# A change to a kernel

A Trainium2 kernel in raw Bass. Each change is traced through the code before it is run; then its result is given, and at the end why.

## The inputs

From the reference program:

~~~python
D_MODEL = 1024
BATCH = 1
SEQ = 128
DEPTH = 2
DEC_BATCH = 1
DEC_SEQ = 512
PAST_LEN = 128
GRID_W = 64
EPS = 1e-6
ML_HEADS = 4
ML_DIM = 64
ML_WIDTH = ML_HEADS * ML_DIM
ML_CHUNK = 128
CM_GROUPS = 4
CM_DIM = 64
CM_WIDTH = CM_GROUPS * CM_DIM
CM_CHUNK = 128
MLA_HEADS = 8
MLA_NOPE = 64
MLA_ROPE = 32
MLA_V = 64
MLA_Q_RANK = 256
MLA_KV_RANK = 256
MLA_WIDTH = MLA_HEADS * MLA_V
MLA_QBLOCK = 128
ROPE_AXIS = MLA_ROPE // 2
ROPE_THETA = 10000.0
MIX_WIDTH = ML_WIDTH + CM_WIDTH + MLA_WIDTH
IN_SPLITS = (ML_WIDTH, ML_WIDTH, ML_WIDTH, ML_WIDTH, ML_HEADS, ML_HEADS, ML_HEADS, ML_HEADS, CM_WIDTH, CM_WIDTH, MLA_Q_RANK, MLA_KV_RANK, MLA_ROPE)
IN_COLS = 4 * ML_WIDTH + 4 * ML_HEADS + 2 * CM_WIDTH + MLA_Q_RANK + MLA_KV_RANK + MLA_ROPE
PEER_HEADS = 8
PEER_NKEYS = 128
PEER_EXPERTS = PEER_NKEYS * PEER_NKEYS
PEER_DKEY = 256
PEER_TOPK = 16
PEER_TOKBLOCK = 128
kernel_name = 'hybrid_mlstm_sgu_mla_peer_diffusion_step'
~~~

The reference program's inputs, by name, type and shape:

~~~text
x_prompt: float32 [1, 128, 1024]
x_sample: float32 [1, 512, 1024]
c: float32 [1, 1024]
cache_mla_ckv: float32 [1, 2, 128, 256]
cache_mla_krope: float32 [1, 2, 128, 32]
state_mlstm_C: float32 [1, 2, 2, 4, 64, 64]
state_mlstm_n: float32 [1, 2, 2, 4, 64]
state_mlstm_m: float32 [1, 2, 2, 4]
c_ctx: float32 [1024]
norm1_g: float32 [2, 1024]
ada_w: float32 [2, 1024, 6144]
ada_b: float32 [2, 6144]
w_in: float32 [2, 1024, 2096]
mlstm_gate_b: float32 [2, 16]
cm_norm_g: float32 [2, 256]
cm_ws: float32 [2, 4, 128, 128]
cm_b: float32 [2, 4, 128]
mla_q_norm_g: float32 [2, 256]
mla_w_uq: float32 [2, 256, 768]
mla_kv_norm_g: float32 [2, 256]
mla_w_ukv: float32 [2, 256, 1024]
w_out: float32 [2, 1024, 1024]
norm2_g: float32 [2, 1024]
peer_w_q: float32 [2, 1024, 2048]
peer_subkeys: float32 [2, 2, 128, 128]
peer_u: float32 [2, 16384, 1024]
peer_v: float32 [2, 16384, 1024]
final_g: float32 [1024]
~~~

## The kernel

This version passes the check below. Parts that the changes do not touch are left out, as marked.

~~~python
import math
from contextlib import ExitStack
import numpy as np
import concourse.bass as bass
from concourse import mybir
F32 = mybir.dt.float32
F32R = mybir.dt.float32r
BF16 = mybir.dt.bfloat16
U32 = mybir.dt.uint32
ALU = mybir.AluOpType
ACT = mybir.ActivationFunctionType
AX = mybir.AxisListType
P = 128
D = 1024
KD = D // P
DEPTH = 2
NT = 5
T = NT * P
# ... lines 19 to 27 left out
RH = 8
TOP = 16
SLOTS = RH * TOP
NKEYS = 128
# ... lines 32 to 35 left out
GB = 64
HOTS = 4
HALF = T // 2
GT = 2
TG = GT * P
TD = T - TG
NB = TD // GB
RING = 8
ROWS_AT = 5
PER = 4
BODY = 8
BODIES = NKEYS // BODY
EXPERTS = NKEYS * NKEYS
# ... lines 49 to 54 left out
class Counts:
    def __init__(self, nc):
        self.nc = nc
        self.sems = []
        self.cleared = []
    def sem(self, name):
        if self.cleared:
            return self.cleared.pop()
        s = self.nc.alloc_semaphore(name)
        self.sems.append(s)
        return s
# ... lines 66 to 72 left out
def build_program(nc, a, o):
    K = Counts(nc)
# ... lines 75 to 83 left out
    rstd = sb("rstd", [P, 16])
    ss = sb("ss", [P, 16])
    eps_col = sb("eps_col", [P, 1])
    one_col = sb("one_col", [P, 1])
    ps = ctx.enter_context(nc.psum_tensor("ps", [P, 8, 512], F32))
    g_dram = nc.dram_tensor("g_dram", [2, 2, D], F32, kind="Internal").ap()
    c_dram = nc.dram_tensor("c_dram", [2, D], F32, kind="Internal").ap()
    gates_dram = nc.dram_tensor("gates_dram", [NB, P, NKEYS * GB], F32, kind="Internal").ap()
    def normalise(act, dve, pe, which, n, first=lambda: None, between=lambda t: None):
        sh, sc = 2 * which, 2 * which + 1
        xn, places = n["x_n"], n["places"]
        if act is not None:
            def high(t):
                act.wait_ge(n["ta"], t + 1)
                act.wait_ge(n["td"], t + 1)
                act.activation(n["hi"](t), n["whole"](t), ACT.Copy).then_inc(n["hs"], 1)
            act.activation(rstd[:, 0:NT], ss[:, 0:NT], ACT.Sqrt, bias=eps_col[:, 0:1], scale=1.0 / D).then_inc(n["rt"], 1)
            first()
            for t in range(NT):
                c = 0 if t == 0 else 1
                act.wait_ge(n["tp"], t + 1)
                if t >= places:
                    act.wait_ge(n["ls"], t - places + 1)
                for k in range(4):
# ... lines 108 to 117 stand in the diff
            link(dve.reciprocal(rstd[:, 0:NT], rstd[:, 0:NT]))
            def scaled(t):
                if t >= 2:
                    dve.wait_ge(n["tp"], t - 1)
                dve.tensor_scalar(xn[:, t % 2, :], x[:, t, :], rstd[:, t:t + 1], None,
                                  ALU.mult).then_inc(n["xn"], 1)
            def low(t):
                dve.wait_ge(n["hs"], t + 1)
                dve.tensor_tensor(n["lo"](t), n["whole"](t), n["hi"](t), ALU.subtract).then_inc(n["ls"], 1)
            scaled(0)
            for t in range(NT):
# ... lines 129 to 134 stand in the diff
                for k in range(4):
                    ins = dve.tensor_scalar(n["whole"](t)[:, 4 + k, :], ps[:, 5 + 2 * (t % 2), k * P:(k + 1) * P],
# ... lines 137 to 143 stand in the diff
            for t in range(NT):
                pe.wait_ge(n["xn"], t + 1)
                if t >= 2:
                    pe.wait_ge(n["ta"], t - 1)
                    pe.wait_ge(n["td"], t - 1)
                for k in range(KD):
                    ins = pe.transpose(ps[:, 4 + 2 * (t % 2) + k // 4, (k % 4) * P:(k % 4 + 1) * P],
                                       xn[:, t % 2, k * P:(k + 1) * P], ident[:, :])
                ins.then_inc(n["tp"], 1)
    def squares(act, sem, done, t, junk):
        act.activation(junk, x[:, t, :], ACT.Square, accum_out=ss[:, t:t + 1]).then_inc(sem, 1)
        act.wait_ge(sem, done + 1)
# ... lines 156 to 163 left out
    def modulate(dve, m, rows, ring, junk, j, first=0):
        n = 2 * (j - first)
        for v in range(2):
            if n + v >= len(junk):
                dve.wait_ge(m["used"], n + v - len(junk) + 1)
            dve.tensor_tensor_reduce(junk[(n + v) % len(junk)], ring[(j - first) % len(ring)], rows[:, v, :], 1.0, 0.0,
                                     ALU.mult, ALU.add, column(j, v)).then_inc(m["used"], 1)
    def finish_modulation(dve, link, which, norm):
        shift, scale = modT[:, 2 * which, :, :], modT[:, 2 * which + 1, :, :]
        at = 4 if which == 0 else 2
# ... lines 174 to 184 stand in the diff
    def layer(l):
        project(l)
        mix_and_retrieve(l)
        gate_matrices(l)
        experts(l)
    def place(at, *tensors):
        with ExitStack() as stack:
            if at:
                sb(f"below_{tensors[0][0]}", [P, at // 4], stack=stack)
            placed = [sb(name, shape, dt, stack) for name, shape, dt in tensors]
# ... lines 195 to 210 left out
    w_hi, w_lo, normT, mod_ring = place(
        117760, ("w_hi", [P, 2, KD, 256], F32R), ("w_lo", [P, 2, KD, 256], F32R),
        ("normT", [P, 2, KD], F32), ("mod_ring", [P, MOD_SLOTS, D], F32))
    w_odd, w_even = place(163520, ("w_odd", [P, KD, 256], F32), ("w_even", [P, KD, 256], F32))
    w_raw = [w_even[:, :, :], w_odd[:, :, :]]
# ... lines 216 to 225 left out
    hd_hi, hd_lo, slots, h2rows, chosen, gates, base = place(
        0, ("hd_hi", [P, KD, TD], F32R), ("hd_lo", [P, KD, TD], F32R), ("slots", [P, 3, TD], F32), ("h2rows", [P, GT, D], F32),
        ("chosen", [P, GT, SLOTS], U32), ("gates", [P, GT, SLOTS], F32), ("base", [P, 1], F32))
    skT, y_gated = place(24576, ("skT", [P, 2, NKEYS], F32), ("y_gated", [P, 2, 256], F32))
# ... lines 230 to 236 left out
    hot, = place(55840, ("hot", [P, TOP, 2 * NT, SLOTS], BF16))
    pqT, topv, topf, best, pos, gsum = place(
        96800, ("pqT", [P, 2, T], F32), ("topv", [P, NT, RH, 2, TOP], F32), ("topf", [P, 2, NT, TOP, RH], BF16),
        ("best", [P, NT, RH, TOP], F32), ("pos", [P, NT, SLOTS], U32), ("gsum", [P, 2, NT, RH], F32))
    topi, rest1, rest, cand = place(
        115040, ("topi", [P, NT, RH, 2, TOP], U32), ("rest1", [P, NT, NKEYS], F32), ("rest", [P, NT, NCAND], F32),
        ("cand", [P, 2, NT, NCAND], F32))
    pos12, posw, posf, shares = place(
        126560, ("pos12", [P, 2, NT, SLOTS], U32), ("posw", [P, 4, NT, SLOTS], BF16), ("posf", [P, 2, NT, SLOTS], BF16),
        ("shares", [P, NT - GT, SLOTS], F32))
    picked_rows, u_raw = place(39456, ("picked_rows", [P, RING, D], F32), ("u_raw", [P, 4, KD, P], F32))
    gmat, = place(88608, ("gmat", [P, 2, NKEYS, GB], F32))
    stage, hot1, hot2 = place(154656, ("stage", [P, 3, 2 * GB], F32), ("hot1", [P, HOTS, 4, NKEYS], F32),
                              ("hot2", [P, HOTS, 4, NKEYS], F32))
    iota, = place(178720, ("iota", [P, NKEYS], F32))
    v_first, = place(24576, ("v_first", [P, D], F32))
    y, v_rest = place(88608, ("y", [P, GT, D], F32), ("v_rest", [P, 3, D], F32))
    gt, v_hi, v_lo, a_hi, a_lo, dots, dots_now, u_hi = place(
        121376, ("gt", [P, 2, NB, 4, GB], F32), ("v_hi", [P, 2, D], F32R), ("v_lo", [P, 2, D], F32R),
        ("a_hi", [P, 4, TD], F32R), ("a_lo", [P, 4, TD], F32R), ("dots", [P, GT, SLOTS], F32),
        ("dots_now", [P, GT, BODY * PER // GT], F32), ("u_hi", [P, 2, KD, P], F32R))
# ... lines 258 to 272 left out
    FIRST = (0, 1, 2, 4, 8, 12, 2 * KD)
    first_mod = dict(slot=[K.sem(f"first_slot{i}") for i in range(len(FIRST) - 1)], used=K.sem("first_used"))
    with nc.Block() as block:
        @block.sync
        def _(sp):
            sp.dma_start(c_rows[:, :, :], a["c"].partition_broadcast(P)).then_inc(c_load0, 16)
            for i in range(len(FIRST) - 1):
                lo, hi = FIRST[i], FIRST[i + 1]
                sp.dma_start(first_ring[:, lo:hi, :], a["ada"][DEPTH - 1, 4 * KD + lo:4 * KD + hi].rearrange("j p d -> p j d")
# ... lines 282 to 288 left out
            sp.dma_start(w_raw[0], a["w_first"][DEPTH - 1]).then_inc(load, 16)
# ... lines 290 to 294 left out
        def _(dve):
            link = chain_of(dve, first_chain)
            dve.memset(eps_col[:, :], EPS).then_inc(pre, 1)
            dve.memset(one_col[:, :], 1.0).then_inc(pre, 1)
# ... lines 299 to 309 left out
        def _(act):
# ... lines 311 to 315 left out
    clear_counts(K.sems)
    K.cleared = list(K.sems)
# ... lines 318 to 322 left out
    w_split = K.sem("w_split")
    a_load = K.sem("a_load")
    g_load = K.sem("g_load")
# ... lines 326 to 331 left out
    n1 = dict(tp=K.sem("n1_psum"), ta=K.sem("n1_act"), td=K.sem("n1_dve"), rt=K.sem("n1_root"),
              xn=K.sem("n1_xn"), x_n=xn, hs=K.sem("n1_hi_ready"), ls=K.sem("n1_lo_ready"), hi=lambda t: n1_hi[:, :, t * P:(t + 1) * P], lo=lambda t: n1_lo[:, :, t * P:(t + 1) * P],
# ... lines 334 to 337 left out
    def project(l):
        def done(c):
            return NT * (c + 1) if c < CMQ else NT * CMQ + 4 * (c - CMQ + 1)
        with nc.Block() as block:
            @block.sync
            def _(sp):
# ... lines 344 to 347 left out
                def load_w(c):
                    if c >= 2:
                        sp.wait_ge(w_split, c - 1)
                    sp.dma_start(w_raw[c % 2], a["w_in"][l, c]).then_inc(w_slot[c % 2], 16)
# ... lines 352 to 365 left out
                sp.dma_start(gate2[:, :, :], g_dram[1].partition_broadcast(P)).then_inc(g_load, 16)
            @block.tensor
            def _(pe):
# ... lines 369 to 380 left out
                for c in range(9):
# ... lines 382 to 385 left out
                    pe.wait_ge(w_split, c + 1)
                    if c < CMQ:
                        for t in range(NT):
# ... lines 389 to 391 left out
                            product(P, 256, c, lambda k, hw: (n1_hi, n1_lo)[hw[0]][:, k, t * P:(t + 1) * P],
                                    lambda k, hw: (w_hi, w_lo)[hw[1]][:, c % 2, k, :])
                    else:
                        wide = P if c == CMQ else QK
                        for b in range(2):
                            for half in range(2):
                                product(wide, HALF, c, lambda k, hw: (w_hi, w_lo)[hw[1]][:, c % 2, k, b * wide:(b + 1) * wide],
                                        lambda k, hw: (n1_hi, n1_lo)[hw[0]][:, k, half * HALF:(half + 1) * HALF])
            @block.scalar
            def _(act):
                def high_w(c):
                    if c >= 1:
                        act.wait_ge(w_slot[c % 2], 16 * ((c + 1) // 2))
                    if c >= 2:
                        act.wait_ge(proj_psum, done(c - 2))
                        act.wait_ge(w_split, c - 1)
                    act.activation(w_hi[:, c % 2, :, :], w_raw[c % 2], ACT.Copy).then_inc(w_high, 1)
# ... lines 409 to 415 left out
                for c in range(9):
# ... lines 417 to 431 left out
                            at = 3 * i + (CV, CQ, CKV).index(c)
                            act.activation(square_junk[:, :], pj(i, c), ACT.Square, accum_out=ss[:, at:at + 1]).then_inc(sq15, 1)
                            squared += 1
                            act.wait_ge(sq15, squared)
                    if c + 2 < 9:
                        high_w(c + 2)
                    if c == CKV:
                        act.activation(rstd[:, 0:15], ss[:, 0:15], ACT.Sqrt, bias=eps_col[:, 0:1], scale=1.0 / 256).then_inc(root15, 1)
                        act.activation(proj_a[:, :, 1, :], proj_a[:, :, 1, :], ACT.Sigmoid).then_inc(sig_done, 1)
            @block.gpsimd
# ... lines 442 to 449 stand in the diff
                normalise(None, dve, None, 0, dict(n1, link=link))
                ring = [mod_ring[:, i, :] for i in range(MOD_SLOTS)]
                junk = [mod_junk[:, :], xn[:, 1, :]]
                def part(j):
                    dve.wait_ge(mod["slot"][j % MOD_SLOTS], 16 * (j // MOD_SLOTS + 1))
                    modulate(dve, mod, c_rows, ring, junk, j)
                    if j in LOW_W:
                        c = LOW_W.index(j) + 2
                        dve.wait_ge(w_high, c + 1)
                        dve.wait_ge(w_split, c)
                        dve.tensor_tensor(w_lo[:, c % 2, :, :], w_raw[c % 2], w_hi[:, c % 2, :, :],
                                          ALU.subtract).then_inc(w_split, 1)
# ... lines 462 to 480 left out
    before_mixers = list(K.sems)
# ... lines 482 to 486 left out
    b_chain = K.sem("b_chain")
# ... lines 488 to 511 left out
    mixer_sems = [s for s in K.sems if s not in before_mixers]
# ... lines 513 to 543 left out
    def mix_and_retrieve(l):
# ... lines 545 to 560 left out
        with nc.Block() as block:
            @block.sync
            def _(sp):
# ... lines 564 to 608 left out
            def _(pe):
# ... lines 610 to 615 left out
                for _ in range(5):
# ... lines 617 to 729 left out
                def scores(n):
                    h, t = units[n]
                    lo, hi, _ = keys(t)
# ... lines 733 to 738 left out
                    mid = min(hi, lo + 512)
                    ins = pe.matmul(ps[:, b, 0:mid - lo], q, kT[0:QK, h, lo:mid], start=True, stop=True)
                    if hi > mid:
                        ins = pe.matmul(ps[:, b + 1, 0:hi - mid], q, kT[0:QK, h, mid:hi], start=True, stop=True)
                    ins.then_inc(s_psum, 1)
                def filler():
                    for _ in range(2):
# ... lines 746 to 833 left out
                def normed_turn(t):
                    b = 2 * (t % 2)
                    pe.wait_ge(n2_xn, t + 1)
                    if t >= GT:
                        pe.wait_ge(rows_back, min(t - GT + 1, GT))
# ... lines 839 to 851 left out
                def query(j, half):
                    b = 4 + 2 * (j % 2) + half
                    pe.wait_ge(wq_split, j + 1)
                    if j < 2:
                        pe.wait_ge(hi_ready, (GT, NT)[half])
                        pe.wait_ge(lo_ready, (GT, NT)[half])
# ... lines 858 to 860 left out
                    for k in range(KD):
                        for m, (wl, hl) in enumerate(PASSES):
                            ins = pe.matmul(ps[:, b, 0:(TG, TD)[half]], (wq_hi, wq_lo)[wl][:, j % 2, k, :], h_part(hl, half)[:, k, :],
# ... lines 864 to 898 left out
                for r in range(TOP):
                    pe.wait_ge(hot_times, r + 1)
                    for half in range(2):
                        for t in range(GT, NT):
                            ins = pe.matmul(ps[:, half, (t - GT) * P:(t - GT + 1) * P], hot[:, r, half * NT + t, :], units2[:, 1, :],
                                            start=(r == 0 and t == GT), stop=(r == TOP - 1 and t == NT - 1))
                        ins = pe.matmul(ps[:, 3, 0:TG], units2[:, half, :], hot[:, r, half * NT:half * NT + GT, :],
                                        start=(r == 0 and half == 0), stop=(r == TOP - 1 and half == 1))
                    if r == TOP // 2:
                        pe.wait_ge(gate_done, 1)
                        for t in range(NT - GT):
# ... lines 910 to 913 left out
            def _(act):
# ... lines 915 to 925 left out
                act.activation(dec[:, 0, 0:1], one_col[:, :], ACT.Exp)
# ... lines 927 to 956 left out
                def exponentials(n):
                    h, t = units[n]
                    lo, hi, _ = keys(t)
# ... lines 960 to 963 left out
                    act.activation(prob[:, n % 2, 0:hi - lo],
                                   ps[:, b:b + 2, :].rearrange("p a b -> p (a b)")[:, 0:hi - lo], ACT.Exp,
# ... lines 966 to 999 left out
                def root(t):
# ... lines 1001 to 1005 left out
                    act.activation(rstd[:, t:t + 1], ss[:, t:t + 1], ACT.Sqrt, bias=eps_col[:, 0:1], scale=1.0 / D).then_inc(n2_root, 1)
                def modulated(t):
                    c = 0 if t == 0 else 1
                    act.wait_ge(n2_psum, t + 1)
                    if t >= 2:
                        act.wait_ge(lo_ready, t - 1)
                        act.wait_ge(rows_psum, min(t - 1, GT))
# ... lines 1013 to 1016 left out
                def high(t):
                    act.wait_ge(n2_act, t + 1)
                    act.wait_ge(n2_dve, t + 1)
                    act.activation(h_tile(0, t), whole2(t), ACT.Copy).then_inc(hi_ready, 1)
# ... lines 1021 to 1034 left out
                high(0)
                modulated(1)
                high(1)
# ... lines 1038 to 1042 left out
                high(2)
                root(4)
                modulated(3)
                high(3)
                modulated(4)
                high(4)
# ... lines 1049 to 1055 left out
                for n, (j, half) in enumerate(queries):
# ... lines 1057 to 1063 left out
                    act.activation(pqT[:, j % 2, half * TG:TG + half * TD], ps[:, 4 + 2 * (j % 2) + half, 0:(TG, TD)[half]],
# ... lines 1065 to 1067 left out
                        if j % 2 == 1 and j >= 9:
                            gate_exps((j - 9) // 2)
                for j in range(2 * RH - 3, 2 * RH):
                    rank_keys(j)
                for h in range(RH - 4, RH):
                    gate_exps(h)
                act.wait_ge(shares_psum, 1)
                act.activation(slots[:, 2, :], ps[:, 2, 0:TD], ACT.Copy)
                act.wait_ge(picked, 1)
                act.activation(slots[:, 0, :], ps[:, 0, 0:TD], ACT.Copy)
                act.activation(slots[:, 1, :], ps[:, 1, 0:TD], ACT.Copy)
            @block.gpsimd
            def _(pool):
                def low_wout(c):
                    pool.wait_ge(wout_high, c + 1)
                    pool.tensor_tensor(wout_lo[:, c % 2, :, :], wout[c % 2], wout_hi[:, c % 2, :, :],
                                       ALU.subtract).then_inc(wout_split, 1)
                def low_wq(j):
                    pool.wait_ge(wq_high, j + 1)
                    pool.tensor_tensor(wq_lo[:, j % 2, :, :], wq[:, j % 3, :, :], wq_hi[:, j % 2, :, :],
                                       ALU.subtract).then_inc(wq_split, 1)
                low_wout(0)
                low_wout(1)
                low_wq(0)
                low_wq(1)
                low_wout(2)
# ... lines 1094 to 1096 left out
                def below_best(h):
                    pool.wait_ge(pairs_done, h + 1)
                    plink(pool.tensor_copy(gsum[:, 0, :, h:h + 1], best[:, :, h, 0:1]))
                    pool.tensor_tensor(best[:, :, h, :], best[:, :, h, :], gsum[:, 0, :, h:h + 1].to_broadcast([P, NT, TOP]),
                                       ALU.subtract).then_inc(gate_in, 1)
# ... lines 1102 to 1115 left out
                pool.tensor_tensor(gates[:, :, :].rearrange("p t (s h) -> p t h s", h=RH), best[:, 0:GT, :, :],
                                   col(gsum[:, 1, 0:GT, :], TOP), ALU.mult)
                pool.tensor_tensor(shares[:, :, :].rearrange("p t (s h) -> p t h s", h=RH), best[:, GT:NT, :, :],
                                   col(gsum[:, 1, GT:NT, :], TOP), ALU.mult).then_inc(gate_done, 1)
            @block.vector
            def _(dve):
# ... lines 1122 to 1140 left out
                link(dve.reciprocal(rstd[:, 0:15], rstd[:, 0:15]))
                for t in range(NT):
                    for i, c in enumerate((CV, CQ, CKV)):
                        ins = dve.scalar_tensor_tensor(pj(t, c), pj(t, c), rstd[:, 3 * t + i:3 * t + i + 1],
# ... lines 1145 to 1147 left out
                link(dve.scalar_tensor_tensor(r_f[:, :], r_f[:, :], 0.0, r_e[:, :], ALU.min, ALU.subtract))
                fwd, bwd_rows = slice(0, H), slice(32, 32 + H)
                for lo, hi in ((0, P), (P, T)):
                    dve.tensor_tensor_scan(r_b[fwd, lo:hi], one_col[fwd, :].to_broadcast([H, hi - lo]), r_f[fwd, lo:hi], 0.0, ALU.mult, ALU.add)
                    rv = slice(hi - 1, lo - 1 if lo else None, -1)
                    link(dve.tensor_tensor_scan(r_b[bwd_rows, rv], one_col[bwd_rows, :].to_broadcast([H, hi - lo]), r_f[bwd_rows, rv], 0.0,
                                                ALU.mult, ALU.add))
                link(dve.tensor_tensor(rowq[:, R_A, :], r_i[:, :], r_b[:, :], ALU.subtract))
                for lo, hi in ((0, P), (P, T)):
                    rv = slice(hi - 1, lo - 1 if lo else None, -1)
                    dve.tensor_tensor_scan(r_u[fwd, lo:hi], rowq[fwd, R_A, lo:hi], rowq[fwd, R_A, lo:hi],
                                           m0[fwd, 0:1] if lo else 0.0, ALU.max, ALU.max)
                    link(dve.tensor_tensor_scan(r_u[bwd_rows, rv], rowq[bwd_rows, R_A, rv], rowq[bwd_rows, R_A, rv],
                                                m0[bwd_rows, 0:1] if lo else 0.0, ALU.max, ALU.max))
# ... lines 1162 to 1171 left out
                dve.tensor_tensor(tiles(rowq[:, R_WK, :]), tiles(rowq[:, R_A, :]), col(r_end[:, :], P), ALU.subtract)
                dve.tensor_tensor(tiles(rowq[:, R_WIN, :]), col(r_prev[:, :], P), tiles(r_u[:, :]), ALU.subtract)
                dve.scalar_tensor_tensor(rowq[:, R_EM, :], r_b[:, :], -1.0, r_u[:, :], ALU.mult, ALU.subtract)
                link(dve.tensor_tensor(r_dec[:, :], r_prev[:, :], r_end[:, :], ALU.subtract))
# ... lines 1176 to 1245 left out
                def maxima(n):
                    h, t = units[n]
                    lo, hi, _ = keys(t)
# ... lines 1249 to 1252 left out
                    link(dve.tensor_reduce(amax[:, n % 4, 0:1],
                                           ps[:, b:b + 2, :].rearrange("p a b -> p (a b)")[:, 0:hi - lo], AX.X, ALU.max))
# ... lines 1255 to 1303 left out
                for t in range(NT):
                    dve.wait_ge(mt_high, t + 1)
                    dve.tensor_tensor(mix_lo[:, :, t * P:(t + 1) * P], turned_mix(t), mix_hi[:, :, t * P:(t + 1) * P],
                                      ALU.subtract).then_inc(mt_low, 1)
# ... lines 1308 to 1315 left out
                def scaled(t):
                    dve.wait_ge(n2_root, t + 1)
                    link(dve.reciprocal(rstd[:, t:t + 1], rstd[:, t:t + 1]))
                    dve.tensor_scalar(xn2[:, t % 2, :], x[:, t, :], rstd[:, t:t + 1], None, ALU.mult).then_inc(n2_xn, 1)
                def modulated(t):
                    c = 0 if t == 0 else 1
                    dve.wait_ge(n2_psum, t + 1)
                    if t >= 2:
                        dve.wait_ge(lo_ready, t - 1)
                        dve.wait_ge(rows_psum, min(t - 1, GT))
# ... lines 1326 to 1329 left out
                def low(t):
                    dve.wait_ge(hi_ready, t + 1)
                    dve.tensor_tensor(h_tile(1, t), whole2(t), h_tile(0, t), ALU.subtract).then_inc(lo_ready, 1)
# ... lines 1333 to 1339 left out
                low(0)
                modulated(1)
                mixed_in(17)
                low(1)
# ... lines 1344 to 1350 left out
                low(2)
                modulated(3)
                scaled(4)
                low(3)
                modulated(4)
                low(4)
# ... lines 1357 to 1410 left out
                link(dve.tensor_tensor(j_at, whole, start, ALU.subtract))
# ... lines 1412 to 1426 left out
                dve.tensor_scalar(chosen[:, :, :], ps[:, 3, 0:TG].rearrange("p (t s) -> p t s", t=GT), base[:, 0:1], None, ALU.add)
    def h_part(hl, g):
        return ((hg_hi, hg_lo) if g == 0 else (hd_hi, hd_lo))[hl]
    def h_tile(hl, t):
        if t < GT:
            return h_part(hl, 0)[:, :, t * P:(t + 1) * P]
        return h_part(hl, 1)[:, :, (t - GT) * P:(t - GT + 1) * P]
# ... lines 1434 to 1471 left out
    u_in = [K.sem(f"u_in{i}") for i in range(4)]
    row_in = [K.sem(f"row_in{i}") for i in range(RING)]
    staged = K.sem("staged")
    hots_ready = K.sem("hots_ready")
    hots_pool = K.sem("hots_pool")
    hots_act = K.sem("hots_act")
    far = K.sem("far")
    pool_quads = K.sem("pool_quads")
    hots_used = K.sem("hots_used")
# ... lines 1481 to 1486 stand in the diff
                                bass.IndirectOffsetOnAxis(ap=chosen[:, m % GT, m // GT:m // GT + 1], axis=0)
                                ).then_inc(row_in[n % RING], 16)
    def gate_matrices(l):
        quads = GB // 4
        turns = NB // 2
        with nc.Block() as block:
            @block.sync
            def _(sp):
                for j in range(4):
                    sp.dma_start(u_raw[:, j, :, :], a["u"][l, j]).then_inc(u_in[j], 16)
                def store(i, b):
                    sp.wait_ge(gm_taken, i * (2 * quads) + (b + 1) * quads + 8)
                    if b == 1 and isinstance(i, int):
                        sp.wait_ge(gm_stored[0], 16 * turns + 16)
                        sp.wait_ge(staged, turns + 1)
                        for q in range(2):
                            blocks = slice(4 * q, 4 * q + 4)
                            sp.dma_start(gt[:, q, 0:NB - 1, :, :].rearrange("p b k t -> p b (k t)"),
                                         gates_dram[0:NB - 1, :, 4 * q * GB:4 * (q + 1) * GB].rearrange("b p n -> p b n")
# ... lines 1506 to 1511 stand in the diff
                    store(i, 1)
                store(turns - 1, 0)
                store(turns - 1, 1)
            @block.vector
            def _(dve):
                dve.wait_ge(e_load, 16)
                dve.sem_inc(staged, 1)
                with dve.Fori(0, turns) as i:
                    dve.tensor_copy(stage[:, :, :], slots[:, :, bass.ds(i * (2 * GB), 2 * GB)]).then_inc(staged, 1)
                    dve.wait_ge(staged, i + 2)
                    for q in range(2 * quads):
                        s = q % HOTS
                        dve.wait_ge(hots_used, i * (2 * quads) + q + 1)
                        for r in range(4):
                            n = q * 4 + r
                            if r == 0:
                                dve.tensor_scalar(hot2[:, s, r, :], iota[:, :], stage[:, 1, n:n + 1], None, ALU.is_equal)
                            ins = dve.tensor_scalar(hot1[:, s, r, :], iota[:, :], stage[:, 0, n:n + 1], stage[:, 2, n:n + 1],
                                                    ALU.is_equal, ALU.mult)
                        ins.then_inc(hots_ready, 1)
                    dve.wait_ge(hots_ready, i * (2 * quads) + 2 * quads)
                    dve.wait_ge(hots_pool, i * (2 * quads) + 2 * quads)
                    dve.wait_ge(hots_act, i * (2 * quads) + 2 * quads)
            @block.gpsimd
            def _(pool):
                for s in mixer_sems:
                    pool.sem_clear(s)
                pool.wait_ge(e_load, 16)
                with pool.Fori(0, turns) as i:
                    pool.wait_ge(staged, i + 2)
                    for q in range(2 * quads):
                        pool.wait_ge(hots_used, i * (2 * quads) + q + 1)
                        pool.sem_inc(pool_quads, 1)
                        for r in range(1, 3):
# ... lines 1546 to 1551 stand in the diff
                with pe.Fori(0, turns) as i:
                    for q in range(2 * quads):
                        s = q % HOTS
                        pe.wait_ge(hots_ready, i * (2 * quads) + q + 1)
                        pe.wait_ge(hots_pool, i * (2 * quads) + q + 1)
                        pe.wait_ge(hots_act, i * (2 * quads) + q + 1)
                        pe.wait_ge(gm_taken, i * (2 * quads) + q + 1)
# ... lines 1559 to 1564 stand in the diff
                act.sem_inc(gm_stored[0], 16)
                act.sem_inc(gm_stored[1], 16)
                act.wait_ge(e_load, 16)
                with act.Fori(0, turns) as i:
                    def gather(n):
                        b, q = n // quads, n % quads
                        if q == 0:
                            act.wait_ge(gm_stored[b], i * 16 + 16)
                        act.wait_ge(hots_used, i * (2 * quads) + n + 1 + HOTS)
                        act.activation(gmat[:, 1 - b, :, q * 4:(q + 1) * 4], ps[:, n % 8, :].rearrange("p (t k) -> p k t", t=4),
                                       ACT.Copy).then_inc(gm_taken, 1)
                    act.wait_ge(staged, i + 2)
                    for q in range(2 * quads):
                        row = hot2[:, q % HOTS, 3, :]
                        act.wait_ge(hots_used, i * (2 * quads) + q + 1)
                        act.activation(row, iota[:, :], ACT.Square, bias=stage[:, 1, q * 4 + 3:q * 4 + 4], scale=-1.0).then_inc(far, 1)
                        if q >= 2:
                            gather(q - 2)
                        act.wait_ge(far, i * (2 * quads) + q + 1)
                        act.activation(row, row, ACT.Relu, bias=one_col[:, 0:1], scale=-1.0).then_inc(hots_act, 1)
                    gather(2 * quads - 2)
                    gather(2 * quads - 1)
    K.cleared = list(mixer_sems)
# ... lines 1588 to 1598 left out
    out_psum = K.sem("out_psum")
    row_used = K.sem("row_used")
    dots_done = K.sem("dots_done")
    dots_act = K.sem("dots_act")
    weights_now = K.sem("weights_now")
    f_chain = K.sem("f_chain")
    x_done = K.sem("x_done")
    f_squares = K.sem("f_squares")
    out_tile = K.sem("out_tile")
    w_first = K.sem("w_first")
# ... lines 1609 to 1614 stand in the diff
        return v_first[:, :] if b % 4 == 0 else v_rest[:, b % 4 - 1, :]
    def experts(l):
        with nc.Block() as block:
            @block.sync
            def _(sp):
                def load_u(g, b):
                    sp.wait_ge(u_split, g * BODY + b - 3)
                    sp.dma_start(u_raw[:, b % 4, :, :], a["u"][l, g * BODY + b]).then_inc(u_in[b % 4], 16)
                def load_v(g, b):
                    if b >= 4 or not isinstance(g, int):
                        sp.wait_ge(v_split, g * BODY + b - 3)
                    sp.dma_start(v_raw(b), a["v"][l, g * BODY + b]).then_inc(v_in[b % 4], 16)
                def load_g(g, q):
                    sp.wait_ge(gated, g * BODY + 4 * q - 4)
                    sp.dma_start(gt[:, q % 2, :, :, :].rearrange("p b k t -> p b (k t)"),
                                 gates_dram[:, :, bass.ds((g * BODY + 4 * q) * GB, 4 * GB)].rearrange("b p n -> p b n")
                                 ).then_inc(g_in[q % 2], 16)
                def body(g, last=False):
                    for b in range(BODY):
                        if not last or b < 4:
                            load_u(g, b + 4)
# ... lines 1636 to 1644 stand in the diff
                sp.wait_ge(hid_psum, NKEYS + 2)
                sp.dma_start(w_raw[0], a["w_first"][l]).then_inc(w_first, 16)
                sp.wait_ge(w_first, 16)
            @block.tensor
            def _(pe):
                pe.sem_inc(hid_psum, 2)
                pe.sem_inc(out_psum, 4)
                def hidden(g, b):
                    pe.wait_ge(u_split, g * BODY + b + 1)
                    if not isinstance(g, int) or g * BODY + b >= 2:
                        pe.wait_ge(a_ready, g * BODY + b - 1)
                    for k in range(KD):
                        for n, (wl, hl) in enumerate(PASSES):
                            ins = pe.matmul(ps[:, b % 2, 0:TD], (u_hi, u_lo)[wl][:, b % 2, k, :], (hd_hi, hd_lo)[hl][:, k, :],
                                            start=(k == 0 and n == 0), stop=(k == KD - 1 and n == 2))
                    ins.then_inc(hid_psum, 1)
                def outputs(g, b, first=False, last=False):
                    pe.wait_ge(v_split, g * BODY + b + 1)
                    pe.wait_ge(a_ready, g * BODY + b + 1)
                    for t in range(NT - GT):
                        for n, (al, vl) in enumerate(PASSES):
                            for half in range(2):
                                ins = pe.matmul(ps[:, 2 + 2 * t + half, :], (a_hi, a_lo)[al][:, b % 4, t * P:(t + 1) * P],
                                                (v_hi, v_lo)[vl][:, b % 2, half * 512:(half + 1) * 512],
                                                start=(first and n == 0), stop=(last and n == 2))
                        if last:
                            ins.then_inc(out_tile, 1)
                    if not last:
                        ins.then_inc(out_psum, 1)
                def body(g, first=False, last=False):
                    for b in range(BODY):
# ... lines 1676 to 1681 stand in the diff
                with pe.Fori(1, BODIES - 1) as i:
                    body(i)
                body(BODIES - 1, last=True)
            @block.scalar
            def _(act):
                def high_u(g, b):
                    act.wait_ge(u_in[b % 4], g * 32 + b // 4 * 16 + 16)
                    act.wait_ge(hid_psum, g * BODY + b + 1)
                    act.activation(u_hi[:, b % 2, :, :], u_raw[:, b % 4, :, :], ACT.Copy).then_inc(u_high, 1)
                def high_v(g, b):
# ... lines 1692 to 1694 left out
                def body(g, last=False):
                    for b in range(BODY):
                        act.wait_ge(hid_psum, g * BODY + b + 3)
                        act.activation(ps[:, b % 2, 0:TD], ps[:, b % 2, 0:TD], ACT.Gelu_apprx_tanh).then_inc(hid_act, 1)
                        if not last or b < BODY - 2:
                            high_u(g, b + 2)
                        act.wait_ge(gated, g * BODY + b + 1)
                        act.wait_ge(out_psum, g * BODY + b + 1)
                        act.activation(a_hi[:, b % 4, :], ps[:, b % 2, 0:TD], ACT.Copy).then_inc(a_high, 1)
                        high_v(g, b)
                high_u(0, 0)
                high_u(0, 1)
                with act.Fori(0, DOT_BODIES) as i:
                    body(i)
                act.wait_ge(dots_done, DOT_BODIES)
                act.activation(dots[:, :, :], dots[:, :, :], ACT.Gelu_apprx_tanh).then_inc(dots_act, 1)
# ... lines 1711 to 1722 stand in the diff
                        pool.wait_ge(row_used, n - RING + 1)
# ... lines 1724 to 1729 stand in the diff
                def low_u(g, b):
                    dve.wait_ge(u_high, g * BODY + b + 1)
                    dve.tensor_tensor(u_lo[:, b % 2, :, :], u_raw[:, b % 4, :, :], u_hi[:, b % 2, :, :],
                                      ALU.subtract).then_inc(u_split, 1)
                low_u(0, 0)
                low_u(0, 1)
                dve.wait_ge(g_own, 32)
                def gate(g, b):
                    dve.wait_ge(g_in[b // 4], g * 16 + 16)
                    dve.wait_ge(hid_act, g * BODY + b + 1)
                    at = ps[:, b % 2, 0:TD].rearrange("p (b t) -> p b t", t=GB)
                    dve.tensor_tensor(at, at, gt[:, b // 4, :, b % 4, :], ALU.mult).then_inc(gated, 1)
                def low_a(g, b):
                    dve.wait_ge(a_high, g * BODY + b + 1)
                    dve.tensor_tensor(a_lo[:, b % 4, :], ps[:, b % 2, 0:TD], a_hi[:, b % 4, :], ALU.subtract).then_inc(a_ready, 1)
                def low_v(g, b):
                    dve.wait_ge(v_high, g * BODY + b + 1)
                    dve.tensor_tensor(v_lo[:, b % 2, :], v_raw(b), v_hi[:, b % 2, :], ALU.subtract).then_inc(v_split, 1)
                def dot(g, m):
                    row = picked_rows[:, m % RING, :]
                    dve.wait_ge(row_in[m % RING], g * (16 * BODY * PER // RING) + m // RING * 16 + 16)
                    dve.tensor_tensor_reduce(row, row, h2rows[:, m % GT, :], 1.0, 0.0, ALU.mult, ALU.add,
                                             dots_now[:, m % GT, m // GT:m // GT + 1]).then_inc(row_used, 1)
                def weigh(g, m):
                    row, to = picked_rows[:, m % RING, :], y[:, m % GT, :]
                    dve.wait_ge(row_in[m % RING], g * (16 * BODY * PER // RING) + m // RING * 16 + 16)
                    dve.wait_ge(row_used, g * (BODY * PER) + m - GT + 1)
                    dve.scalar_tensor_tensor(to, row, dots_now[:, m % GT, m // GT:m // GT + 1], to, ALU.mult, ALU.add).then_inc(row_used, 1)
                def body(g, picked_row, last=False):
                    for b in range(BODY):
                        gate(g, b)
                        picked_row(g, PER * b)
                        if not last or b < BODY - 2:
                            low_u(g, b + 2)
                        low_a(g, b)
                        picked_row(g, PER * b + 1)
                        picked_row(g, PER * b + 2)
                        low_v(g, b)
                        picked_row(g, PER * b + 3)
                each = BODY * PER // GT
                with dve.Fori(0, DOT_BODIES) as i:
                    body(i, dot)
# ... lines 1772 to 1778 stand in the diff
                def weights(i):
                    dve.wait_ge(row_used, i * (BODY * PER) + DOTS)
                    dve.tensor_copy(dots_now[:, :, :], dots[:, :, bass.ds(i * each, each)]).then_inc(weights_now, 1)
                    dve.wait_ge(weights_now, i + 1)
                with dve.Fori(0, BODIES - DOT_BODIES - 1) as i:
                    weights(i)
                    body(i + DOT_BODIES, weigh)
                weights(BODIES - DOT_BODIES - 1)
                body(BODIES - 1, weigh, last=True)
                dve.wait_ge(row_used, 2 * DOTS)
                dve.wait_ge(g_load, 16)
                for t in range(NT):
                    which = gate2[:, (0 if t == 0 else 1), :]
                    if t < GT:
                        add = y[:, t, :]
                        link(dve.tensor_tensor(add, add, which, ALU.mult))
                    else:
                        add = picked_rows[:, t % 2, :]
                        dve.wait_ge(out_tile, t - GT + 1)
                        at = 2 + 2 * (t - GT)
                        link(dve.tensor_tensor(add, ps[:, at:at + 2, :].rearrange("p a b -> p (a b)"), which, ALU.mult))
# ... lines 1800 to 1806 stand in the diff
    f_norm = nc.alloc_semaphore("f_norm")
    f_out = nc.alloc_semaphore("f_out")
    with nc.Block() as block:
        @block.sync
        def _(sp):
            sp.dma_start(fg[:, :], a["final_g"].partition_broadcast(P)).then_inc(f_load, 16)
            for t in range(NT):
                sp.wait_ge(f_norm, t + 2)
                sp.dma_start(o["y"][t * P:(t + 1) * P, :], x[:, t, :]).then_inc(f_out, 16)
            sp.wait_ge(f_out, 16 * NT)
        @block.scalar
        def _(act):
            act.activation(rstd[:, 0:NT], ss[:, 0:NT], ACT.Sqrt, bias=eps_col[:, 0:1], scale=1.0 / D).then_inc(f_sq, 1)
        @block.vector
        def _(dve):
            dve.wait_ge(f_sq, 1)
            dve.wait_ge(f_load, 16)
            dve.reciprocal(rstd[:, 0:NT], rstd[:, 0:NT]).then_inc(f_norm, 1)
            dve.wait_ge(f_norm, 1)
            for t in range(NT):
                dve.scalar_tensor_tensor(x[:, t, :], x[:, t, :], rstd[:, t:t + 1], fg[:, :], ALU.mult,
                                         ALU.mult).then_inc(f_norm, 1)
ROPE_SWAP = np.r_[8:16, 0:8, 24:32, 16:24]
def constants():
# ... lines 1831 to 1846 left out
    return {
        "ident": eye, "units2": np.stack([NKEYS * eye, eye], axis=1).astype(bf16), "ident_b": eye.astype(bf16), "maskb": np.tile(maskb, (1, 1, H)).astype(bf16), "sel8": sel8, "cos_sin": cos_sin,
        "iota": np.tile(np.arange(NKEYS, dtype=f), (P, 1)),
# ... lines 1850 to 1857 left out
def lay_out(x_prompt, x_sample, c, cache_mla_ckv, cache_mla_krope, state_mlstm_C, state_mlstm_n, state_mlstm_m,
# ... lines 1859 to 1882 left out
    return {
# ... lines 1884 to 1899 left out
        "u": peer_u.reshape(L, NKEYS, NKEYS, KD, P).transpose(0, 1, 4, 3, 2),
        "v": peer_v.reshape(L, NKEYS, NKEYS, D),
# ... lines 1902 to 1924 left out
~~~

## The check

Each version is built for the chip and then run in the instruction-level simulator with its race detector on. The run must end, and the outputs must be finite and agree with the reference within bounds. A version can fail by a data race, a semaphore race, a deadlock, NaN or inf, wrong values, a read of memory that it has not written, or a refusal by the build. The simulator fills memory that was never written with NaN and refuses most reads of bytes that still belong to an earlier tile.

## Change 1, to the kernel above

~~~diff
--- before.py
+++ after.py
@@ -108,10 +108,8 @@
                     ins = act.activation(n["whole"](t)[:, k, :], ps[:, 4 + 2 * (t % 2), k * P:(k + 1) * P],
                                          ACT.Identity, bias=modT[:, sh, k, c:c + 1], scale=modT[:, sc, k, c:c + 1])
                 ins.then_inc(n["ta"], 1)
-                if t >= 1:
-                    high(t - 1)
+                high(t)
                 between(t)
-            high(NT - 1)
         if dve is not None:
             link = n["link"]
             dve.wait_ge(n["rt"], 1)
@@ -129,6 +127,8 @@
                 c = 0 if t == 0 else 1
                 if t + 1 < NT:
                     scaled(t + 1)
+                if t == 1:
+                    low(0)
                 dve.wait_ge(n["tp"], t + 1)
                 if t >= places:
                     dve.wait_ge(n["ls"], t - places + 1)
@@ -137,7 +137,7 @@
                                             modT[:, sc, 4 + k, c:c + 1], modT[:, sh, 4 + k, c:c + 1],
                                             ALU.mult, ALU.add)
                 ins.then_inc(n["td"], 1)
-                if t >= 1:
+                if t >= 2:
                     low(t - 1)
             low(NT - 1)
         if pe is not None:
@@ -174,11 +174,7 @@
         dve.tensor_tensor(shift, shift, col(mod_bias[:, at, :], 2), ALU.add)
         link(dve.tensor_tensor(scale, scale, col(mod_bias[:, at + 1, :], 2), ALU.add))
         link(dve.scalar_tensor_tensor(scale, scale, 1.0, col(norm, 2), ALU.add, ALU.mult))
-    def clear_counts(sems, gathered=()):
-        for s in gathered:
-            nc.gpsimd.wait_ge(s, 16 * (2 * GT * SLOTS // RING))
-        for s in gathered:
-            nc.gpsimd.dma_reset(range(s.num, s.num + 1))
+    def clear_counts(sems):
         for s in sems:
             nc.gpsimd.sem_clear(s)
         nc.all_engine_barrier()
@@ -442,8 +438,12 @@
             def _(pool):
                 for c in range(2):
                     pool.wait_ge(w_high, c + 1)
-                    pool.tensor_tensor(w_lo[:, c % 2, :, :], w_raw[c % 2], w_hi[:, c % 2, :, :],
-                                       ALU.subtract).then_inc(w_split, 1)
+                    for k in range(0, KD, 2):
+                        ins = pool.tensor_tensor(w_lo[:, c % 2, k:k + 2, :], w_raw[c % 2][:, k:k + 2, :], w_hi[:, c % 2, k:k + 2, :],
+                                                 ALU.subtract)
+                    ins.then_inc(w_split, 1)
+                for s in rested_sems:
+                    pool.sem_clear(s)
             @block.vector
             def _(dve):
                 link = chain_of(dve, a_chain)
@@ -1481,6 +1481,7 @@
     gm_taken = K.sem("gm_taken")
     gm_stored = [K.sem(f"gm_stored{i}") for i in range(2)]
     g_own = K.sem("g_own")
+    g_part = K.sem("g_part")
     def gather(pool, n):
         table, m = ("u_rows", n) if n < GT * SLOTS else ("v_rows", n - GT * SLOTS)
         pool.indirect_dma_start(picked_rows[:, n % RING, :], None, a[table],
@@ -1506,6 +1507,10 @@
                                          ).then_inc(g_in[q], 16)
                             sp.dma_start(gt[:, q, NB - 1, :, :], gmat[:, 0, blocks, :]).then_inc(g_own, 16)
                         sp.dma_start(v_first[:, :], a["v"][l, 0]).then_inc(v_in[0], 16)
+                        for (lo, hi), done in (((32, 80), g_part), ((0, 32), gm_stored[1]), ((80, NKEYS), gm_stored[1])):
+                            sp.dma_start(gates_dram[NB - 1, :, lo * GB:hi * GB],
+                                         gmat[:, 0, lo:hi, :].rearrange("p a b -> p (a b)")).then_inc(done, 16)
+                        return
                     sp.dma_start(gates_dram[i * 2 + b], gmat[:, 1 - b, :, :].rearrange("p a b -> p (a b)")).then_inc(gm_stored[b], 16)
                 with sp.Fori(0, turns - 1) as i:
                     store(i, 0)
@@ -1546,6 +1551,8 @@
                             n = q * 4 + r
                             ins = pool.tensor_scalar(hot2[:, q % HOTS, r, :], iota[:, :], stage[:, 1, n:n + 1], None, ALU.is_equal)
                         ins.then_inc(hots_pool, 1)
+                for n in range(PER):
+                    gather(pool, n)
             @block.tensor
             def _(pe):
                 pe.sem_inc(hots_used, HOTS)
@@ -1559,6 +1566,9 @@
                         for r in range(4):
                             ins = pe.matmul(ps[:, q % 8, r * P:(r + 1) * P], hot2[:, s, r, :], hot1[:, s, r, :], start=True, stop=True)
                         ins.then_inc(hots_used, 1)
+                pe.wait_ge(gm_taken, turns * 2 * quads + 1)
+                for _ in range(4):
+                    pe.matmul(ps[:, 0, :], hot2[:, 0, 0, :], hot1[:, 0, :, :].rearrange("p a b -> p (a b)"), start=True, stop=True)
             @block.scalar
             def _(act):
                 act.sem_inc(gm_taken, 8)
@@ -1609,6 +1619,7 @@
     late_sems = u_in + row_in + gm_stored + [g_load] + [
         s for s in mixer_sems if s not in K.cleared] + K.sems[K.sems.index(gm_stored[1]) + 1:]
     early_sems = [s for s in K.sems if s not in late_sems and s not in mixer_sems]
+    rested_sems = [s for s in late_sems if s not in row_in and s is not g_load]
     DOT_BODIES = BODIES // 2
     DOTS = GT * SLOTS
     def v_raw(b):
@@ -1636,9 +1647,10 @@
                             load_v(g, b + 4)
                         if b % 4 == 3 and not last:
                             load_g(g, 2 + b // 4)
-                sp.wait_ge(gm_stored[1], 16 * (NB // 2) + 16)
+                sp.wait_ge(g_part, 16)
                 for b in range(1, 4):
                     load_v(0, b)
+                sp.wait_ge(gm_stored[1], 16 * (NB // 2) + 32)
                 with sp.Fori(0, BODIES - 1) as i:
                     body(i)
                 body(BODIES - 1, last=True)
@@ -1676,6 +1688,8 @@
                         if not last or b < BODY - 2:
                             hidden(g, b + 2)
                         outputs(g, b, first=first and b == 0, last=last and b == BODY - 1)
+                for k in range(KD):
+                    pe.matmul(ps[:, 7, 0:TD], hd_hi[:, 0, 0:P], hd_hi[:, k, :], start=True, stop=True)
                 hidden(0, 0)
                 hidden(0, 1)
                 body(0, first=True)
@@ -1711,12 +1725,13 @@
                 with act.Fori(DOT_BODIES, BODIES - 1) as i:
                     body(i)
                 body(BODIES - 1, last=True)
+                act.activation(rstd[:, 14:15], one_col[:, :], ACT.Sqrt)
                 for t in range(NT):
                     act.wait_ge(x_done, t + 1)
                     squares(act, f_squares, t, t, picked_rows[:, 2 + t, :])
             @block.gpsimd
             def _(pool):
-                for n in range(RING):
+                for n in range(PER, RING):
                     gather(pool, n)
                 for j in range(NKEYS):
                     for n in range(RING + PER * j, min(RING + PER * (j + 1), 2 * DOTS)):
@@ -1724,6 +1739,14 @@
                         gather(pool, n)
                     for s in early_sems[2 * j:2 * j + 2]:
                         pool.sem_clear(s)
+                pool.wait_ge(row_used, 2 * DOTS)
+                for s in row_in:
+                    pool.wait_ge(s, 16 * (2 * DOTS // RING))
+                for s in row_in:
+                    pool.dma_reset(range(s.num, s.num + 1))
+                    pool.sem_clear(s)
+                pool.wait_ge(x_done, 1)
+                pool.sem_clear(g_load)
             @block.vector
             def _(dve):
                 link = chain_of(dve, f_chain)
@@ -1772,7 +1795,7 @@
                     dve.wait_ge(row_used, i * (BODY * PER) + BODY * PER)
                     dve.tensor_copy(dots[:, :, bass.ds(i * each, each)], dots_now[:, :, :]).then_inc(dots_done, 1)
                     dve.wait_ge(dots_done, i + 1)
-                dve.wait_ge(gm_stored[1], 16 * (NB // 2) + 16)
+                dve.wait_ge(gm_stored[1], 16 * (NB // 2) + 32)
                 link(dve.memset(y[:, :, :], 0.0))
                 dve.wait_ge(dots_act, 1)
                 link(dve.tensor_tensor(dots[:, :, :], dots[:, :, :], gates[:, :, :], ALU.mult))
@@ -1800,7 +1823,6 @@
                     dve.tensor_tensor(x[:, t, :], x[:, t, :], add, ALU.add).then_inc(x_done, 1)
     with nc.Fori(0, DEPTH) as l:
         layer(l)
-        clear_counts(late_sems, row_in)
     fg = sb("fg", [P, D])
     f_load = nc.alloc_semaphore("f_load")
     f_sq = nc.alloc_semaphore("f_sq")
~~~

### Trace

1. Hunks in order.
   - `normalise`, act: `high(t)` moves into trip t, and the trailing `high(NT-1)` goes. It touches `ta`, `td`, `hs`.
   - `normalise`, dve: `low(0)` moves to the top of trip 1; later lows run from t=2. It touches `ls`.
   - `clear_counts` loses `gathered`; its call at the end of each layer goes too.
   - `project`, pool: the `w_lo` subtract becomes four pieces, then `rested_sems` are cleared.
   - New semaphore `g_part`.
   - `store`: the last block leaves in three DMAs.
   - `gate_matrices`: pool gathers rows 0..3; PE adds four matmuls into bank 0.
   - `experts`: split waits on sp, bank 7 matmuls on PE, a Sqrt into `rstd[:, 14:15]`, a pool tail that resets `row_in` and `g_load`, and a new count on dve.

2. Can `normalise` deadlock?
   - dve runs scaled(0), scaled(1), waits tp≥1 and raises td=1. Act raises ta=1, and high(0) waits ta≥1, td≥1, then hs=1.
   - dve trip 1: scaled(2) needs tp≥1, low(0) needs hs≥1, ls=1, then td=2. Act's high(1) needs td≥2, which follows. PE tile 2 needs ta≥1 and td≥1.
   - `places` is on an unseen line. The old code could not run with 1: dve trip 1 would wait ls≥1 before its own low(0). So it is at least 2.
   - With 2: trip 2 needs ls≥1 (done in trip 1), trip 3 needs ls≥2 (low(1) ends trip 2), and trip 4 needs ls≥3 (low(2) ends trip 3). low(4) comes last. Each tile is lowered once.
   - Act's wait at t=2 is also ls≥1, and low(0) depends only on high(0). The cycle does not form.
   - `between(t)` now follows high(t); its body is passed from an unseen line. In the printed dve part no wait depends on it except through act reaching its next trip.

3. Does `w_split` cover all four pieces?
   - The increment sits on the last piece. The Trainium skill's GPSIMD page says each core takes instruction N+1 after finishing its share of N, and an instruction completes when all eight cores have drained. The pieces share partitions and name different k, so no core reads another core's output.
   - k=0,2,4,6 covers KD=8. The operands are SBUF, and nothing touches PSUM.

4. Is the clear of `rested_sems` ordered?
   - The list is `late_sems` without `row_in` and `g_load`: `u_in`, `gm_stored`, mixer semaphores reused by experts, and everything allocated after `gm_stored[1]`, `g_part` included.
   - Last uses are in experts; next uses are in the mixer block or `gate_matrices`. The block edge separates them from the clear in `project`. `gate_matrices` already starts with `pool.sem_clear(s)` over `mixer_sems` with no wait, and the old `clear_counts` cleared before its barrier, so the running kernel already depends on that edge joining the engines.
   - Does `project` raise any of them? `g_load` is raised there by the `gate2` DMA, and it is excluded. `w_first` is raised and waited in experts only. The list is bound before `layer(l)` is called.

5. `row_in` and `g_load`.
   - 512 gathers over 8 slots give 64 each, so 16·64=1024, equal to `16 * (2 * DOTS // RING)`.
   - dve passes each row wait before raising `row_used`; `pool.wait_ge(row_used, 2 * DOTS)` (512) therefore follows every dve wait. The reset and clear come after both.
   - `g_load`: dve's `wait_ge(g_load, 16)` precedes its first `x_done`, and pool waits x_done≥1 before the clear. The next raise is in the next `project`.

6. The split store.
   - `store(2, 1)` waits gm_taken≥2·32+32+8=104, which is 8+96, so all gathers into gmat are done.
   - Keys 32..80, 0..32 and 80..128 cover 128. `gm_stored[1]`: 16 seed + 32 from turns 0 and 1 + 32 = 80, and `16 * (NB // 2) + 32` is 80. Act's largest wait is 48, before these DMAs issue. Waiting for the full total is the safe use when two DMAs share a count.
   - Is `g_part` enough for the v loads? gmat plane 0 starts at 88608, 256 bytes per key. y takes 88608–96800, v_rest 96800–109088: offsets 8192–20480, keys 32–80 exactly.
   - y covers keys 0..32. The dve memset waits for 80, and `g_own` (32) was waited earlier for the gt copies. Keys 80..128 end at 121376, where gt starts.
   - `load_g` reads block NB-1 only inside `body`, after the wait for 80.

7. Early gathers.
   - Slots 0..3 occupy 39456–55840. The set at 0 ends at 39428, `hot` starts at 55840, and u_raw is at 72224. gmat, stage, hot1, hot2 and iota lie higher; v_first is at 24576–28672. Nothing printed in this block uses the span.
   - `chosen` is from the block before. Experts then starts at n=4, and slot 0 reuse at n=8 waits row_used≥1.

8. Bank 0 matmuls in `gate_matrices`.
   - The last act read of bank 0 is gather(24) of turn 2, raising gm_taken to 8+64+25=97. The wait is 3·32+1=97, and act is its only writer after the seed.
   - hot1 and hot2 slot 0 were last written at q=28 (hot1's four rows and hot2 r=0 by dve), which PE has already waited for. Nothing rewrites them before the block ends. N=512 fp32 fills exactly one bank.

9. Bank 7 matmuls in experts read hd_hi (F32R on both sides), 384 columns. Gate gathers of bank 7 ended with the previous block. The real accumulation on bank 7 opens with `start=(first and n == 0)` on the same queue, and the Trainium skill's PSUM page says such a matmul clears the bits and overwrites. No other engine reads bank 7 before `out_tile`.

10. `rstd[:, 14:15]`: 16 columns exist, `one_col` was set at the start, and column 14 is rewritten by act in a later block before dve reads 0:15. Harmless.

11. Weighing. No printed line breaks an order or a count. The riskiest new access is the v_rest load under only `g_part`, closed by `(32, 80)` matching bytes 96800–109088. The clears rest on the block edge, already relied on by `gate_matrices`. Residual risk is in unseen lines (`between`, how reset behaves inside a block, one more semaphore). The forecast is that the check should pass.

Verdict before the run: it passes the check (chance of passing: 83 in 100).

### Result

The version passed the check. It also gave the right result on a Trainium2 chip.

## Why change 1 passed

A near version failed with a semaphore race:

~~~text
SemaphoreRace: DVE (I-6074) increments semaphore 133:b_chain from 0 to 1 but is not ordered after Pool (I-5924), which cleared it: on hardware the increment may land before that and be discarded.
~~~

From that version to this one:

~~~diff
--- before.py
+++ after.py
@@ -443,4 +443,6 @@
                                                  ALU.subtract)
                     ins.then_inc(w_split, 1)
+                for s in rested_sems:
+                    pool.sem_clear(s)
             @block.vector
             def _(dve):
@@ -1077,6 +1079,4 @@
             @block.gpsimd
             def _(pool):
-                for s in rested_sems:
-                    pool.sem_clear(s)
                 def low_wout(c):
                     pool.wait_ge(wout_high, c + 1)
~~~

The easiest place to break was the new clear of `rested_sems`, now that `clear_counts(late_sems, row_in)` with its `all_engine_barrier` is gone from the layer loop. `late_sems` takes in `s for s in mixer_sems if s not in K.cleared`, the mixer counts that were handed out again, and `b_chain` is allocated among the mixer semaphores.

This version clears them in `project`, on Pool, after `ins.then_inc(w_split, 1)`. No printed line of `project` raises or waits on a listed count; `g_load`, which that block does raise, is excluded. The block ends between the clear and the first increment in `mix_and_retrieve`.

The near version put the same two lines at the head of Pool's stream in `mix_and_retrieve`. The message names DVE raising `133:b_chain` from 0 to 1 while "not ordered after Pool (I-5924), which cleared it". Nothing there ordered that DVE increment after Pool's clear. The line that binds `b_chain` to DVE's chain is left out; the message supplies that use.

The deciding rule, that an increment must be ordered after the clear, comes from the message. That a block edge gives this order follows from the two runs: only the block differs. `gate_matrices` clears `mixer_sems` inside its own block; their next use under the mixer names comes after a block edge.

The trace in hindsight. Step 4 decided it: it placed the last use in `experts`, the next in the mixer block or `gate_matrices`, and rested the clear on the block edge. One clause of it is loose: in the printed lines `gm_stored[0]` is last used in `gate_matrices`, not in `experts`, which is earlier and leaves the argument standing. The recount agrees: 1024 for each `row_in`, 80 for `gm_stored[1]`, 97 for `gm_taken`, keys 32 to 80 for `v_rest`.

Step 4 took the block edge from what the kernel already relied on, not from a stated rule; the pass, set beside the near version's race, settles that. The value of `places` and the body of `between` in step 2 rest on left-out lines. For step 7, the write of `chosen` is printed, at the end of DVE's stream in `mix_and_retrieve`, so its being complete before the gathers rests on the block edge as well. The pass settles these, and the `dma_reset` inside a block, for the simulator; the chip run gave the right result too.

To carry over. When a barriered clear of reused semaphores is moved into a block's instruction stream, list every count cleared, aliases from the free list included, and check that no engine or DMA, the clearing engine's own included, raises or waits on one in that same block without an order before or after the clear.
